# Router stage: a deeper ring for the one-hot tiles, and gate stores spread over the next token tile's activation loop

A Trainium2 kernel in raw Bass, reviewed for correctness before it was run.

## The reference

~~~python
import jax, jax.numpy as jnp
from jax import lax
import numpy as np
D_MODEL = 1024
BATCH = 1
SEQ = 512
DEPTH = 2
CHUNK = 64
Q_BLOCK = 128
EPS = 1e-6
GDN_WIDTH = D_MODEL // 2
GDN_HEAD_DIM = 128
GDN_HEADS = GDN_WIDTH // GDN_HEAD_DIM
CONV_K = 4
FOX_WIDTH = D_MODEL - GDN_WIDTH
FOX_HEAD_DIM = 64
FOX_HEADS = FOX_WIDTH // FOX_HEAD_DIM
MEM_TOKENS = 256
MEM_HEADS = 4
MEM_HEAD_DIM = D_MODEL // MEM_HEADS
PEER_HEADS = 8
PEER_KEYS = 128
PEER_EXPERTS = PEER_KEYS * PEER_KEYS
PEER_QDIM = 256
PEER_HALF = PEER_QDIM // 2
PEER_TOPK = 16
PEER_TOKEN_BLOCK = 128
IN_COLS = 3 * GDN_WIDTH + GDN_WIDTH + 2 * GDN_HEADS + 3 * FOX_WIDTH + FOX_HEADS
kernel_name = "hybrid_gdn_fox_peer_trunk"
def rms_norm(x, gain):
    xf = x.astype(jnp.float32)
    y = xf * lax.rsqrt(jnp.mean(xf * xf, axis=-1, keepdims=True) + EPS)
    return (y * gain.astype(jnp.float32)).astype(x.dtype)
def l2_norm(x):
    xf = x.astype(jnp.float32)
    return xf * lax.rsqrt(jnp.sum(xf * xf, axis=-1, keepdims=True) + EPS)
def causal_depthwise_conv(x, w):
    return lax.conv_general_dilated(x, w.astype(x.dtype), window_strides=(1,),
                                    padding=[(CONV_K - 1, 0)],
                                    dimension_numbers=('NWC', 'WIO', 'NWC'),
                                    feature_group_count=x.shape[-1])
def gated_delta_rule(q, k, v, log_alpha, beta):
    B, T, H, dk = q.shape
    dv = v.shape[-1]
    n = T // CHUNK
    def chunks(a):
        return jnp.swapaxes(a.reshape(B, n, CHUNK, H, *a.shape[3:]), 2, 3)
    q = chunks(q) * (dk ** -0.5)
    k = chunks(k)
    v = chunks(v)
    g = jnp.cumsum(chunks(log_alpha), axis=-1)
    b = chunks(beta)
    causal = jnp.tril(jnp.ones((CHUNK, CHUNK), bool))
    strict = jnp.tril(jnp.ones((CHUNK, CHUNK), bool), -1)
    diff = g[..., :, None] - g[..., None, :]
    decay = jnp.where(causal, jnp.exp(jnp.where(causal, diff, 0.0)), 0.0)
    k_beta = k * b[..., None]
    a = jnp.where(strict, jnp.einsum('bnhik,bnhjk->bnhij', k_beta, k) * decay, 0.0)
    eye = jnp.eye(CHUNK, dtype=jnp.float32)
    t_inv = lax.linalg.triangular_solve(eye + a, jnp.broadcast_to(eye, a.shape),
                                        left_side=True, lower=True)
    w = jnp.einsum('bnhij,bnhjk->bnhik', t_inv, k_beta * jnp.exp(g)[..., None])
    u = jnp.einsum('bnhij,bnhjv->bnhiv', t_inv, v * b[..., None])
    qk = jnp.where(causal, jnp.einsum('bnhik,bnhjk->bnhij', q, k) * decay, 0.0)
    q_dec = q * jnp.exp(g)[..., None]
    k_dec = k * jnp.exp(g[..., -1:] - g)[..., None]
    g_last = jnp.exp(g[..., -1])
    def step(state, inp):
        w_c, u_c, qd_c, kd_c, qk_c, gl_c = inp
        v_new = u_c - jnp.einsum('bhck,bhkv->bhcv', w_c, state)
        o = jnp.einsum('bhck,bhkv->bhcv', qd_c, state) + jnp.einsum('bhij,bhjv->bhiv', qk_c, v_new)
        state = state * gl_c[..., None, None] + jnp.einsum('bhck,bhcv->bhkv', kd_c, v_new)
        return state, o
    xs = tuple(jnp.moveaxis(t, 1, 0) for t in (w, u, q_dec, k_dec, qk, g_last))
    s0 = jnp.zeros((B, H, dk, dv), jnp.float32)
    _, o = lax.scan(step, s0, xs)
    return jnp.swapaxes(jnp.moveaxis(o, 0, 1), 2, 3).reshape(B, T, H, dv)
def forgetting_attention(q, k, v, log_f):
    B, T, H, d = q.shape
    nb = T // Q_BLOCK
    c = jnp.cumsum(log_f, axis=1).transpose(0, 2, 1)
    kh = k.transpose(0, 2, 1, 3)
    vh = v.transpose(0, 2, 1, 3)
    qb = q.transpose(0, 2, 1, 3).reshape(B, H, nb, Q_BLOCK, d).transpose(2, 0, 1, 3, 4)
    cb = c.reshape(B, H, nb, Q_BLOCK).transpose(2, 0, 1, 3)
    pos_k = jnp.arange(T)
    scale = d ** -0.5
    def block(args):
        q_i, c_i, i = args
        pos_q = i * Q_BLOCK + jnp.arange(Q_BLOCK)
        s = jnp.einsum('bhqd,bhkd->bhqk', q_i, kh) * scale + c_i[..., :, None] - c[..., None, :]
        s = jnp.where(pos_k[None, :] <= pos_q[:, None], s, -jnp.inf)
        p = jax.nn.softmax(s, axis=-1)
        return jnp.einsum('bhqk,bhkd->bhqd', p, vh)
    o = lax.map(block, (qb, cb, jnp.arange(nb)))
    return o.transpose(1, 0, 3, 2, 4).reshape(B, T, H, d)
def hybrid_mixer(h, w_in, conv_w, a_log, dt_bias, gdn_out_norm, fox_q_norm, fox_k_norm, fox_f_bias, w_out):
    B, T, _ = h.shape
    f32 = jnp.float32
    proj = h @ w_in
    o1 = 3 * GDN_WIDTH
    o2 = o1 + GDN_WIDTH
    o3 = o2 + GDN_HEADS
    o4 = o3 + GDN_HEADS
    o5 = o4 + 3 * FOX_WIDTH
    gdn_qkv, gdn_gate, gdn_a, gdn_b, fox_qkv, fox_f = jnp.split(proj, [o1, o2, o3, o4, o5], axis=-1)
    gdn_qkv = jax.nn.silu(causal_depthwise_conv(gdn_qkv, conv_w))
    gq, gk, gv = jnp.split(gdn_qkv, 3, axis=-1)
    gq = l2_norm(gq.reshape(B, T, GDN_HEADS, GDN_HEAD_DIM))
    gk = l2_norm(gk.reshape(B, T, GDN_HEADS, GDN_HEAD_DIM))
    gv = gv.reshape(B, T, GDN_HEADS, GDN_HEAD_DIM).astype(f32)
    log_alpha = -jnp.exp(a_log.astype(f32)) * jax.nn.softplus(gdn_a.astype(f32) + dt_bias.astype(f32))
    beta = jax.nn.sigmoid(gdn_b.astype(f32))
    o_gdn = gated_delta_rule(gq, gk, gv, log_alpha, beta)
    o_gdn = rms_norm(o_gdn, gdn_out_norm) * jax.nn.silu(
        gdn_gate.reshape(B, T, GDN_HEADS, GDN_HEAD_DIM).astype(f32))
    fq, fk, fv = jnp.split(fox_qkv, 3, axis=-1)
    fq = rms_norm(fq.reshape(B, T, FOX_HEADS, FOX_HEAD_DIM), fox_q_norm).astype(f32)
    fk = rms_norm(fk.reshape(B, T, FOX_HEADS, FOX_HEAD_DIM), fox_k_norm).astype(f32)
    fv = fv.reshape(B, T, FOX_HEADS, FOX_HEAD_DIM).astype(f32)
    log_f = jax.nn.log_sigmoid(fox_f.astype(f32) + fox_f_bias.astype(f32))
    o_fox = forgetting_attention(fq, fk, fv, log_f)
    y = jnp.concatenate([o_gdn.reshape(B, T, GDN_WIDTH), o_fox.reshape(B, T, FOX_WIDTH)], axis=-1)
    return y.astype(h.dtype) @ w_out
def memory_cross_attention(h, mem, mem_norm, w_mq, w_mkv, mq_norm, mk_norm, w_mo):
    B, T, D = h.shape
    M = mem.shape[1]
    f32 = jnp.float32
    mem_h = rms_norm(mem, mem_norm)
    q = rms_norm((h @ w_mq).reshape(B, T, MEM_HEADS, MEM_HEAD_DIM), mq_norm).astype(f32)
    k, v = jnp.split(mem_h @ w_mkv, 2, axis=-1)
    k = rms_norm(k.reshape(B, M, MEM_HEADS, MEM_HEAD_DIM), mk_norm).astype(f32)
    v = v.reshape(B, M, MEM_HEADS, MEM_HEAD_DIM).astype(f32)
    s = jnp.einsum('bthd,bmhd->bhtm', q, k) * (MEM_HEAD_DIM ** -0.5)
    p = jax.nn.softmax(s, axis=-1)
    o = jnp.einsum('bhtm,bmhd->bthd', p, v).reshape(B, T, D).astype(h.dtype)
    return o @ w_mo
def peer_ffn(h, w_pq, sub_keys, expert_u, expert_v):
    B, T, D = h.shape
    M = B * T
    hf = h.reshape(M, D)
    q = (hf @ w_pq).reshape(M, PEER_HEADS, 2, PEER_HALF)
    s1 = jnp.einsum('mhd,hnd->mhn', q[:, :, 0], sub_keys[0]).astype(jnp.float32)
    s2 = jnp.einsum('mhd,hnd->mhn', q[:, :, 1], sub_keys[1]).astype(jnp.float32)
    v1, i1 = lax.top_k(s1, PEER_TOPK)
    v2, i2 = lax.top_k(s2, PEER_TOPK)
    cand_s = (v1[..., :, None] + v2[..., None, :]).reshape(M, PEER_HEADS, PEER_TOPK * PEER_TOPK)
    cand_i = (i1[..., :, None] * PEER_KEYS + i2[..., None, :]).reshape(M, PEER_HEADS, PEER_TOPK * PEER_TOPK)
    top_s, top_pos = lax.top_k(cand_s, PEER_TOPK)
    idx = jnp.take_along_axis(cand_i, top_pos, axis=-1)
    gate = jax.nn.softmax(top_s, axis=-1)
    nb = M // PEER_TOKEN_BLOCK
    def block(args):
        x_b, idx_b, g_b = args
        u = expert_u[idx_b]
        act = jax.nn.gelu(jnp.einsum('mhkd,md->mhk', u, x_b).astype(jnp.float32))
        return jnp.einsum('mhk,mhkd->md', act * g_b, expert_v[idx_b].astype(jnp.float32))
    y = lax.map(block, (hf.reshape(nb, PEER_TOKEN_BLOCK, D),
                        idx.reshape(nb, PEER_TOKEN_BLOCK, PEER_HEADS, PEER_TOPK),
                        gate.reshape(nb, PEER_TOKEN_BLOCK, PEER_HEADS, PEER_TOPK)))
    return y.reshape(B, T, D).astype(h.dtype)
def setup_inputs(seed: int = 0) -> dict:
    key = jax.random.key(seed)
    ks = jax.random.split(key, 26)
    nrm = jax.random.normal
    D = D_MODEL
    def gain(k, n):
        return 1.0 + 0.02 * nrm(k, (DEPTH, n), jnp.float32)
    dt = jnp.exp(jax.random.uniform(ks[5], (DEPTH, GDN_HEADS), jnp.float32,
                                    minval=np.log(1e-3), maxval=np.log(1e-1)))
    return {
        "x": nrm(ks[0], (BATCH, SEQ, D), jnp.float32),
        "mem": nrm(ks[1], (BATCH, MEM_TOKENS, D), jnp.float32),
        "mix_norm": gain(ks[2], D),
        "w_in": nrm(ks[3], (DEPTH, D, IN_COLS), jnp.float32) * D ** -0.5,
        "conv_w": nrm(ks[4], (DEPTH, CONV_K, 1, 3 * GDN_WIDTH), jnp.float32) * CONV_K ** -0.5,
        "a_log": jnp.log(jax.random.uniform(ks[6], (DEPTH, GDN_HEADS), jnp.float32, minval=1.0, maxval=16.0)),
        "dt_bias": dt + jnp.log(-jnp.expm1(-dt)),
        "gdn_out_norm": gain(ks[7], GDN_HEAD_DIM),
        "fox_q_norm": gain(ks[8], FOX_HEAD_DIM),
        "fox_k_norm": gain(ks[9], FOX_HEAD_DIM),
        "fox_f_bias": 2.0 + 0.5 * nrm(ks[10], (DEPTH, FOX_HEADS), jnp.float32),
        "w_out": nrm(ks[11], (DEPTH, D, D), jnp.float32) * D ** -0.5,
        "xattn_norm": gain(ks[12], D),
        "mem_norm": gain(ks[13], D),
        "w_mq": nrm(ks[14], (DEPTH, D, D), jnp.float32) * D ** -0.5,
        "w_mkv": nrm(ks[15], (DEPTH, D, 2 * D), jnp.float32) * D ** -0.5,
        "mq_norm": gain(ks[16], MEM_HEAD_DIM),
        "mk_norm": gain(ks[17], MEM_HEAD_DIM),
        "w_mo": nrm(ks[18], (DEPTH, D, D), jnp.float32) * D ** -0.5,
        "ffn_norm": gain(ks[19], D),
        "w_pq": nrm(ks[20], (DEPTH, D, PEER_HEADS * PEER_QDIM), jnp.float32) * D ** -0.5,
        "sub_keys": nrm(ks[21], (DEPTH, 2, PEER_HEADS, PEER_KEYS, PEER_HALF), jnp.float32) * PEER_HALF ** -0.5,
        "expert_u": nrm(ks[22], (DEPTH, PEER_EXPERTS, D), jnp.float32) * D ** -0.5,
        "expert_v": nrm(ks[23], (DEPTH, PEER_EXPERTS, D), jnp.float32) * PEER_HEADS ** -0.5,
    }
def reference(x, mem, mix_norm, w_in, conv_w, a_log, dt_bias, gdn_out_norm, fox_q_norm, fox_k_norm,
              fox_f_bias, w_out, xattn_norm, mem_norm, w_mq, w_mkv, mq_norm, mk_norm, w_mo,
              ffn_norm, w_pq, sub_keys, expert_u, expert_v):
    for l in range(DEPTH):
        h = rms_norm(x, mix_norm[l])
        x = x + hybrid_mixer(h, w_in[l], conv_w[l], a_log[l], dt_bias[l], gdn_out_norm[l],
                             fox_q_norm[l], fox_k_norm[l], fox_f_bias[l], w_out[l])
        h = rms_norm(x, xattn_norm[l])
        x = x + memory_cross_attention(h, mem, mem_norm[l], w_mq[l], w_mkv[l], mq_norm[l], mk_norm[l], w_mo[l])
        h = rms_norm(x, ffn_norm[l])
        x = x + peer_ffn(h, w_pq[l], sub_keys[l], expert_u[l], expert_v[l])
    return x
_drawn_inputs = setup_inputs
def setup_inputs(seed=0):
    import zlib
    import numpy as np
    out = dict(_drawn_inputs(seed))
    spreads = {}
    factors = {'xattn_norm': 3.627, 'mem_norm': 3.042, 'mq_norm': 3.55, 'mk_norm': 3.547}
    for name, (base, spread) in spreads.items():
        noise = np.random.default_rng([zlib.crc32(name.encode()), seed]).standard_normal(out[name].shape)
        drawn = base * np.exp(spread * noise) if base else spread * noise
        out[name] = __import__('jax').numpy.asarray(drawn.astype(out[name].dtype))
    for name, factor in factors.items():
        out[name] = (out[name] * factor).astype(out[name].dtype)
    return out
~~~

## The kernel before

This version passed the check below.

Parts that the change does not touch are left out, as marked.

~~~python
import concourse.bass as bass
import numpy as np
from concourse import mybir
from contextlib import ExitStack
P = 128
D = 1024
SEQ = 512
DEPTH = 2
NT = SEQ // P
DC = D // P
CH = 64
GH = 4
FH = 8
FD = 64
MEM = 256
MT = MEM // P
MH = 4
PH = 8
TOPK = 16
CONV_K = 4
NEXP_HI = 128
EPS = 1e-6
N_PAIRS = 11
PAIR_VS, PAIR_OUT, PAIR_MQ, PAIR_MK, PAIR_MV, PAIR_MO, PAIR_PQ = 3, 4, 5, 6, 7, 8, 9
NEG = -1e30
HOT = 4
HOTS = P // HOT
SAVED = 64
U_PER_T = SAVED // NT
U_SPREAD = 4
QUAD = 4
PC = {}
_at = 0
for _name, _n in (("mix", DC), ("xattn", DC), ("mem", DC), ("ffn", DC), ("conv", 12 * CONV_K), ("gdn_out", 1),
                  ("fox_q", 1), ("fox_k", 1), ("mq", 2), ("mk", 2), ("dt", GH), ("a_log", GH), ("f_bias", FH)):
    PC[_name] = _at
    _at += _n
NPAR = _at
LEVELS = 6
NROW = 24
CC = {}
_at = 0
for _name, _n in (("ident", P), ("ones", P), ("tri_chunk", P), ("tri", P), ("strict", P),
                  ("level", LEVELS * P), ("causal", P), ("iota", P), ("row", 2 * NROW - 1), ("row2", 2 * NROW - 2), ("bias", 6)):
    CC[_name] = _at
    _at += _n
NCONST = _at
def constants():
    r = np.arange(P)
    a, b = r[:, None], r[None, :]
    same = (a // CH) == (b // CH)
    c = np.zeros((P, NCONST), np.float32)
# ... lines 53 to 61 left out
    put("causal", np.where(b <= a, 0.0, NEG))
    put("iota", np.broadcast_to(b, (P, P)))
    put("row", np.repeat(np.arange(2 * NROW - 1)[None, :] == NROW - 1, P, axis=0))
    q = np.arange(2 * NROW - 2)[None, :]
    put("row2", np.where(a < FD, q == NROW - 2, q == NROW - 1))
    put("bias", np.broadcast_to(np.array([EPS, 0.0, 0.0, 0.0, 0.0, 0.0]), (P, 6)))
    put_rows = c[0:NROW, CC["bias"]:]
    put_rows[:, 1] = [1.0] * 8 + [1.0 / FD] * 16
    put_rows[:, 2] = [np.log(P ** -0.5)] * 4 + [0.0] * 4 + [np.log(FD ** -0.5)] * 8 + [0.0] * 8
    return c
def trunk_kernel(nc, x, mem, weights, params, consts, keys, expert_u, expert_v, out):
    f32, u32 = mybir.dt.float32, mybir.dt.uint32
    ALU, ACT, AX = mybir.AluOpType, mybir.ActivationFunctionType, mybir.AxisListType
    f32r = mybir.dt.float32r
    gates_dram = nc.dram_tensor("gates_dram", (NEXP_HI, P, SEQ), f32, kind="Internal").ap()
    acts_dram = nc.dram_tensor("acts_dram", (SAVED, P, SEQ), f32, kind="Internal").ap()
    ctx = ExitStack()
    with ctx:
        def sb(name, shape, dt=f32):
            return ctx.enter_context(nc.sbuf_tensor(name, shape, dt))
        def sem(name):
            return ctx.enter_context(nc.semaphore(name))
        X = sb("X", [P, NT, D])
        ARENA = 45096
        WRING = ARENA - 2 * DC * 512
        HT = WRING - DC * SEQ
# ... lines 88 to 93 left out
        PS = ctx.enter_context(nc.psum_tensor("PS", [P, 8, 512], f32))
# ... lines 95 to 114 left out
        def area(name, offset, *dims, dt=f32):
            n = int(np.prod(dims))
            assert offset + n <= ARENA, (name, offset, dims)
            return nc.alloc_sbuf_tensor_at(name, [P, *dims], dt, offset=base + 4 * offset)[:]
        def area_r(name, offset, *dims):
            return area(name, offset, *dims, dt=f32r)
        def along(v, n):
            a = v.shape[1]
            return v.rearrange("p (a o) -> p a o", o=1).to_broadcast([P, a, n])
        def over(v, n):
            b = v.shape[1]
            return v.rearrange("p (o b) -> p o b", o=1).to_broadcast([P, n, b])
        def heads(bank):
            return PS[:, bank, :].rearrange("p (h n) -> p h n", n=P)
        hT = area("hT", HT, DC, SEQ)
        wring = area("wring", WRING, 2, DC, 512)
        hn = area("hn", HT - 3 * D, 2, D)
        junk = area("junk", HT - D, D)
        RW = SEQ + CONV_K - 1
# ... lines 134 to 145 left out
        A = hT[:, 0:4, :]
# ... lines 147 to 163 left out
        gcol = stats[:, 160:176]
        beg = stats[:, 176:192]
        esuf = stats[:, 192:208]
        ccol = stats[:, 208:240]
        glast = sb("glast", [P, GH, SEQ // CH])
        nmax = sb("nmax", [P, 32])
        rsum = sb("rsum", [P, 32])
        rinv = sb("rinv", [P, 32])
        memx = area("memx", 0, MT, D)
        memT = area("memT", 2048, DC, MEM)
        qx = area("qx", 4096, DC, SEQ)
        kx = area("kx", 8192, DC, MEM)
        vx = area("vx", 10240, MT, D)
        xtmp = area("xtmp", 12288, 8, 512)
        h_hi, h_lo = area_r("h_hi", 0, DC, SEQ), area_r("h_lo", 4096, DC, SEQ)
        qp = area("qp", 8192, 16, SEQ)
        keys_sb = area("keys_sb", 16384, 16, P)
        scores = area("scores", 18432, NT, 16 * P)
        hot = area("hot", 8192, 2, 2, HOT * P)
        u_raw = area("u_raw", 10240, 2, DC * P)
        u_hi, u_lo = area_r("u_hi", 12288, 2, DC * P), area_r("u_lo", 14336, 2, DC * P)
        act_ring = area("act_ring", 16384, 2, SEQ)
        picked = area("picked", 17408, 3, P)
        digitf = area("digitf", 17792, 2, P)
        digits = area("digits", 18048, 2, P, dt=u32)
        gstage = area("gstage", 26624, NEXP_HI, P)
        rest = area("rest", 43008, 4, P)
        cand = area("cand", 43520, 2 * P)
        cand2 = area("cand2", 43776, 2 * P)
        v_raw = area("v_raw", 8192, 2, D)
        v_hi, v_lo = area_r("v_hi", 17408, 2 * QUAD, D), area_r("v_lo", 25600, 2 * QUAD, D)
        g_hi, g_lo = area_r("g_hi", 33792, 2 * QUAD, SEQ), area_r("g_lo", 37888, 2 * QUAD, SEQ)
        gate_ring = area("gate_ring", 41984, 2, SEQ)
        saved_ring = area("saved_ring", 43008, 2, SEQ)
        wt_ring = area("wt_ring", 44032, 2, SEQ)
        top = sb("top", [P, 16, TOPK])
        topi = sb("topi", [P, 16, TOPK], u32)
        topf = sb("topf", [P, 16, TOPK])
        best = sb("best", [P, PH, TOPK])
        besti = sb("besti", [P, PH, TOPK], u32)
        pickT = sb("pickT", [P, 3, P])
        x_loaded, const_loaded, out_stored = sem("x_loaded"), sem("const_loaded"), sem("out_stored")
        par_loaded, mem_loaded, keys_loaded = sem("par_loaded"), sem("mem_loaded"), sem("keys_loaded")
# ... lines 207 to 210 left out
        def lsem(name):
            s = sem(name)
            local.append(s)
            return s
        stage_done = lsem("stage_done")
        rstd_ready, hn_ready, transposed, gained = lsem("rstd_ready"), lsem("hn_ready"), lsem("transposed"), lsem("gained")
# ... lines 217 to 238 left out
        h_parts = lsem("h_parts")
        hot_ready, spread_done, spread_stored = lsem("hot_ready"), lsem("spread_done"), lsem("spread_stored")
        bc_done = lsem("bc_done")
        gates_out = lsem("gates_out")
        act_saved = [lsem("act_saved0"), lsem("act_saved1")]
        u_loaded = [lsem("u_loaded0"), lsem("u_loaded1")]
# ... lines 245 to 261 left out
        SCORE_BANKS = (0, 1, 7)
        block = ctx.enter_context(nc.Block())
        @block.sync
        def _(sp):
            sp.dma_start(X[:], x.rearrange("(t p) d -> p t d", p=P)).then_inc(x_loaded, 16)
            with nc.sync.Fori(0, DEPTH) as l:
                w_layer = weights[bass.ds(l, 1)].rearrange("l q s p n -> (l q) s p n")
                with nc.sync.Fori(0, N_PAIRS) as q:
                    for s in range(2):
                        sp.wait_ge(w_free[s], l * N_PAIRS + q + 1)
                        sp.dma_start(wring[:, s].rearrange("p c n -> p (c n)"),
                                     w_layer[bass.ds(q, 1), s].rearrange("q p n -> (q p) n")).then_inc(w_loaded[s], 16)
                u_layer = expert_u[bass.ds(l, 1)].rearrange("l i p n -> (l i) p n")
                v_layer = expert_v[bass.ds(l, 1)].rearrange("l (i p) n -> p (l i) n", p=P)
                def load_u(n, slot):
                    sp.wait_ge(uhi_ready, n + 1)
                    sp.wait_ge(ulo_ready, n + 1)
                    sp.dma_start(u_raw[:, slot], u_layer[bass.ds(n, 1)].rearrange("i p n -> (i p) n")).then_inc(u_loaded[slot], 16)
                sp.wait_ge(stage_done, 4 * (S_PQ + 1))
                with nc.sync.Fori(0, SAVED // 2) as j:
# ... lines 282 to 284 left out
                with nc.sync.Fori(0, SAVED // QUAD) as g:
                    for k in range(2 * QUAD):
# ... lines 287 to 291 left out
                        sp.wait_ge(vlo_ready, g * (2 * QUAD) + k + 1)
                        sp.dma_start(v_raw[:, slot], v_layer[:, bass.ds(tile, 1), :].rearrange("p o n -> p (o n)")).then_inc(v_loaded[slot], 16)
                        sp.wait_ge(wt_ready, g * (2 * QUAD) + k + 1)
                        sp.dma_start(gate_ring[:, slot], gates_dram[bass.ds(tile, 1)].rearrange("i p n -> (i p) n")).then_inc(gate_loaded[slot], 16)
                        if not fresh:
                            sp.dma_start(saved_ring[:, slot], acts_dram[bass.ds(tile, 1)].rearrange("i p n -> (i p) n")).then_inc(saved_loaded[slot], 16)
                sp.wait_ge(stage_done, 4 * (S_PEER + 1))
                layer_end(sp, l)
# ... lines 300 to 302 left out
        def _(pe):
# ... lines 304 to 316 left out
            def channel_tile(bank, s, m, src, n, done):
                for c in range(DC):
                    last = mm(PS[:, bank, 0:n], wring[:, s, c, m * P:(m + 1) * P], src[:, c, 0:n], start=c == 0, stop=c == DC - 1)
                last.then_inc(done, 1)
                return last
            def token_tile(bank_ap, s, src, t, cols, done):
                for c in range(DC):
                    last = mm(bank_ap, src[:, c, t * P:(t + 1) * P], wring[:, s, c, 0:cols], start=c == 0, stop=c == DC - 1)
                last.then_inc(done, 1)
                return last
            def out_projection(l, q, n0):
                for s in range(2):
# ... lines 329 to 333 left out
                for i, lhsT in enumerate(lhsTs):
                    pe.wait_ge(sq_ready, base + i + 1)
                    mm(PS[0:NROW, 0, :], lhsT, squares[:, (base + i) % 2, :], start=i == 0, stop=i == len(lhsTs) - 1).then_inc(ss_done, 1)
            def spread_rows(base, rs_count, heads_of, rows, n=SEQ):
                pe.wait_ge(rs_ready, rs_count)
                for i, lhsTs in enumerate(heads_of):
                    k = base + i
                    if i >= 4:
                        pe.wait_ge(normed, k - 3)
                    part = P // len(lhsTs)
                    for half, lhsT in enumerate(lhsTs):
                        last = mm(PS[half * part:(half + 1) * part, 2 + i % 4, 0:n], lhsT, rows[:, 0:n], start=True, stop=True)
                    last.then_inc(bc_done, 1)
            pe.wait_ge(const_loaded, 16)
            for s in range(2):
                pe.sem_inc(w_free[s], 1)
            with nc.tensor.Fori(0, DEPTH) as l:
                pe.sem_inc(act_done, 2)
                pe.sem_inc(spread_done, 2)
                pe.sem_inc(half_free[0], 1)
                pe.sem_inc(half_free[1], 1)
                norm_transposes(0, NT)
                stage_end(pe, l, S_NORM1)
                with nc.tensor.Fori(0, 3) as q:
                    for s in range(2):
                        weights_ready(l, q, s)
                        for m in range(4):
                            pe.wait_ge(raw_stored, q * 8 + s * 4 + m + 1)
                            channel_tile(s * 4 + m, s, m, hT, SEQ, proj_done)
                        pe.drain().then_inc(w_free[s], 1)
                weights_ready(l, PAIR_VS, 0)
                pe.wait_ge(raw_stored, 8 + 16 + 4)
                for t in range(NT):
                    token_tile(PS[:, t, :], 0, hT, t, 512, proj_done)
                pe.drain().then_inc(w_free[0], 1)
                weights_ready(l, PAIR_VS, 1)
                pe.wait_ge(raw_stored, 8 + 16 + 5)
# ... lines 371 to 375 left out
                spread_rows(0, 1, [[sel(i, NROW)] for i in range(8)]
                            + [[sel(8 + 2 * i + half, NROW, FD) for half in range(2)] for i in range(8)], rows_T[0:NROW, :])
                stage_end(pe, l, S_PREP)
                pe.wait_ge(gate_cols, 1)
                for t in range(NT):
                    la_t, lf_t = la[:, t * GH:(t + 1) * GH], lf[:, t * FH:(t + 1) * FH]
                    mm(PS[:, 0, t * GH:(t + 1) * GH], tri_chunk, la_t, start=True, stop=True)
                    mm(PS[:, 1, t * GH:(t + 1) * GH], strict, la_t, start=True, stop=True)
                    mm(PS[0:GH, 2, t * P:(t + 1) * P], la_t, tri_chunk, start=True, stop=True)
                    for e in range(t + 1):
                        lf_e = lf[:, e * FH:(e + 1) * FH]
                        mm(PS[:, 3, t * FH:(t + 1) * FH], tri if e == t else ones, lf_e, start=e == 0, stop=e == t)
                    for e in range(t + 1):
                        lf_e = lf[:, e * FH:(e + 1) * FH]
                        last = mm(PS[0:FH, 4, t * P:(t + 1) * P], lf_e, tri if e == t else ones, start=e == 0, stop=e == t)
                last.then_inc(cums_done, 1)
                pe.wait_ge(cums_stored, 1)
                for h in range(GH):
                    bank = 5 + h % 3
                    if h >= 3:
                        pe.wait_ge(gb_stored, h - 2)
                    mm(PS[:, bank, :], sel(h, GH), row_T[0:GH, :], start=True, stop=True).then_inc(gb_done, 1)
                stage_end(pe, l, S_GATES)
                for t in range(NT):
# ... lines 400 to 403 left out
                    for h in range(GH):
                        hs = slice(h * P, (h + 1) * P)
                        q_h, k_h, v_h = conv[:, h, ts], conv[:, 4 + h, ts], conv[:, 8 + h, ts]
                        mm(PS[:, b, hs], k_h, k_h, start=True, stop=True)
                        mm(PS[:, b + 1, hs], k_h, q_h, start=True, stop=True)
                        nc.tensor.transpose(PS[:, b + 2, hs], k_h, ident)
                        last = nc.tensor.transpose(PS[:, b + 3, hs], v_h, ident)
# ... lines 411 to 480 left out
                def fox_scores(i):
# ... lines 482 to 486 left out
                    mm(PS[:, bank, 0:n], raw[rows, 16 + h // 2, 3 + t * P:3 + (t + 1) * P],
                       raw[rows, 20 + h // 2, 3:3 + n], start=True, stop=False)
                    mm(PS[:, bank, 0:n], sel(h, FH), crow_T[0:FH, 0:n], start=False, stop=True).then_inc(att_done, 1)
                def fox_values(i):
                    t, h = i // FH, i % FH
# ... lines 492 to 556 left out
                for i in range(MH):
                    pe.wait_ge(normed, 20 + i + 1)
                    mm(PS[:, 2 + i % 4, 0:MEM], sel(i, NROW), xtmp[0:NROW, 5, 0:MEM], start=True, stop=True).then_inc(bc_done, 1)
                stage_end(pe, l, S_XNORM)
                FI = NT * FH
# ... lines 562 to 607 left out
                for t in range(NT):
                    if t >= 2:
                        pe.wait_ge(sc_stored, t - 1)
                    for k in range(16):
                        last = mm(PS[:, 4 * (t % 2) + k // 4, (k % 4) * P:(k % 4 + 1) * P], qp[:, k, t * P:(t + 1) * P], keys_sb[:, k, :],
                                  start=True, stop=True)
                    last.then_inc(sc_done, 1)
                stage_end(pe, l, S_PQ)
                def parts_product(bank_ap, a_hi, a_lo, b_hi, b_lo, first, final):
                    mm(bank_ap, a_hi, b_hi, start=first, stop=False)
                    mm(bank_ap, a_hi, b_lo, start=False, stop=False)
                    return mm(bank_ap, a_lo, b_hi, start=False, stop=final)
                def expert_acts(n, slot):
                    pe.wait_ge(uhi_ready, n + 3)
# ... lines 622 to 627 left out
                    last.then_inc(act_done, 1)
                for t in range(NT):
                    with nc.tensor.Fori(0, (U_PER_T - U_SPREAD) // 2) as j:
                        for slot in range(2):
                            expert_acts(j * 2 + (t * U_PER_T + slot), slot)
                    pe.wait_ge(picks_ready, t + 1)
                    for k in range(3):
                        last = nc.tensor.transpose(PS[:, 4, k * P:(k + 1) * P], picked[:, k, :], ident)
                    last.then_inc(pickT_done, 1)
                    with nc.tensor.Fori(0, U_SPREAD // 2) as j:
                        for slot in range(2):
                            expert_acts(j * 2 + ((t + 1) * U_PER_T - U_SPREAD + slot), slot)
                            for m in range(HOTS // U_SPREAD):
                                step = j * (2 * HOTS // U_SPREAD) + (t * HOTS + slot * (HOTS // U_SPREAD) + m)
                                pe.wait_ge(hot_ready, step + 1)
                                pe.wait_ge(spread_stored, step + 1)
                                for e in range(HOT):
                                    es = slice(e * P, (e + 1) * P)
                                    last = mm(PS[:, 5 + m % 2, es], hot[:, m % 2, 1, es], hot[:, m % 2, 0, es], start=True, stop=True)
                                last.then_inc(spread_done, 1)
                stage_end(pe, l, S_PICK)
                with nc.tensor.Fori(0, SAVED // QUAD) as g:
                    for r in range(QUAD):
                        expert_acts(g * QUAD + (SAVED + r), r % 2)
                    for fresh in range(2):
                        for i in range(2 * NT):
                            t, half = i // 2, i % 2
                            pe.wait_ge(y_added, g * (4 * NT) + fresh * 2 * NT + i + 1)
                            for r in range(QUAD):
                                k = fresh * QUAD + r
                                if i == 0:
                                    pe.wait_ge(vhi_ready, g * (2 * QUAD) + k + 3)
                                    pe.wait_ge(vlo_ready, g * (2 * QUAD) + k + 3)
                                    pe.wait_ge(whi_ready, g * (2 * QUAD) + k + 1)
                                    pe.wait_ge(wlo_ready, g * (2 * QUAD) + k + 3)
                                ts, hs = slice(t * P, (t + 1) * P), slice(half * 512, (half + 1) * 512)
                                last = parts_product(PS[:, 2 + i % 4, :], g_hi[:, k, ts], g_lo[:, k, ts], v_hi[:, k, hs], v_lo[:, k, hs],
                                                     r == 0, r == QUAD - 1)
# ... lines 666 to 670 left out
        def _(act):
# ... lines 672 to 687 left out
            with nc.scalar.Fori(0, DEPTH) as l:
                act.dma_start(par[:], params[bass.ds(l, 1)].rearrange("l p n -> (l p) n")).then_inc(par_loaded, 16)
                act.wait_ge(par_loaded, l * 16 + 16)
                act.sem_inc(raw_stored, 8)
                act.sem_inc(gelu_done, 2)
                act.sem_inc(uhi_ready, 2)
                act.sem_inc(vhi_ready, 2)
                act.sem_inc(spread_stored, 2)
                rstd(0, X, NT)
                stage_end(act, l, S_NORM1)
                with nc.scalar.Fori(0, 3) as q:
                    for b in range(8):
                        act.wait_ge(proj_done, q * 8 + b + 1)
                        fn(raw[:, bass.ds(q * 8 + b, 1), 3:RW].rearrange("p o n -> p (o n)"), PS[:, b, :], ACT.Copy).then_inc(raw_stored, 1)
                for t in range(NT):
                    act.wait_ge(proj_done, 24 + t + 1)
# ... lines 704 to 811 left out
                FI = NT * FH
# ... lines 813 to 843 left out
                for t in range(NT):
                    act.wait_ge(sc_done, t + 1)
                    fn(scores[:, t, :], PS[:, 4 * (t % 2):4 * (t % 2) + 4, :].rearrange("p b n -> p (b n)"), ACT.Copy).then_inc(sc_stored, 1)
                stage_end(act, l, S_PQ)
                def split_u(n, half_n, slot):
                    act.wait_ge(u_loaded[slot], half_n * 16 + 16)
                    act.wait_ge(act_done, n + 1)
                    fn(u_hi[:, slot, :], u_raw[:, slot, :], ACT.Copy).then_inc(uhi_ready, 1)
                def gelu(n, slot):
                    act.wait_ge(act_done, n + 3)
                    fn(act_ring[:, slot, :], PS[:, slot, :], ACT.Gelu_apprx_tanh).then_inc(gelu_done, 1)
                def gelu_saved(n, half_n, slot, first=False):
                    if not first:
                        act.wait_ge(act_saved[slot], half_n * 16)
                    gelu(n, slot)
                    act.wait_ge(gelu_done, n + 3)
                    act.dma_start(acts_dram[bass.ds(n, 1)].rearrange("i p n -> (i p) n"), act_ring[:, slot]).then_inc(act_saved[slot], 16)
                def acts_pair(j, first=False, second=False):
                    split_u(j * 2, j, 0)
                    if not first:
                        gelu_saved(j * 2 - 1, j - 1, 1, second)
                    split_u(j * 2 + 1, j, 1)
                    gelu_saved(j * 2, j, 0, first)
                for t in range(NT):
                    j0 = t * U_PER_T // 2
                    pairs = (U_PER_T - U_SPREAD) // 2
                    if t == 0:
                        acts_pair(0, first=True)
                        acts_pair(1, second=True)
                    with nc.scalar.Fori(2 if t == 0 else 0, pairs) as j:
                        acts_pair(j + j0)
                    act.wait_ge(gate_diff, t + 1)
                    fn(picked[:, 2, :], picked[:, 2, :], ACT.Exp).then_inc(gate_exp, 1)
                    act.wait_ge(pickT_done, t + 1)
                    fn(pickT[:, 0:3, :].rearrange("p k n -> p (k n)"), PS[:, 4, 0:3 * P], ACT.Copy).then_inc(pickT_stored, 1)
                    if t:
                        act.wait_ge(gates_out, 64 * t)
                    with nc.scalar.Fori(0, U_SPREAD // 2) as j:
                        for slot in range(2):
                            jj = j + (j0 + pairs)
                            if slot == 0:
                                split_u(jj * 2, jj, 0)
                                gelu_saved(jj * 2 - 1, jj - 1, 1)
                            else:
                                split_u(jj * 2 + 1, jj, 1)
                                gelu_saved(jj * 2, jj, 0)
                            for m in range(HOTS // U_SPREAD):
                                step = j * (2 * HOTS // U_SPREAD) + (slot * (HOTS // U_SPREAD) + m)
                                act.wait_ge(spread_done, step + (t * HOTS + 3))
                                fn(gstage[:, :, bass.ds(step * HOT, HOT)],
                                   PS[:, 5 + m % 2, :].rearrange("p (e i) -> p i e", i=P), ACT.Copy).then_inc(spread_stored, 1)
                    act.wait_ge(spread_stored, 2 + (t + 1) * HOTS)
                    for i in range(0, NEXP_HI, 32):
                        act.dma_start(gates_dram[i:i + 32, :, t * P:(t + 1) * P].rearrange("i j t -> j i t"),
                                      gstage[:, i:i + 32, :]).then_inc(gates_out, 16)
                gelu_saved(SAVED - 1, SAVED // 2 - 1, 1)
                act.wait_ge(gates_out, 64 * NT)
                for slot in range(2):
                    act.wait_ge(act_saved[slot], 16 * SAVED // 2)
                stage_end(act, l, S_PICK)
                with nc.scalar.Fori(0, SAVED // QUAD) as g:
                    def split_v(k):
                        act.wait_ge(v_loaded[k % 2], g * (16 * QUAD) + 16 * (k // 2) + 16)
                        act.wait_ge(half_free[k // QUAD], g + 1)
                        fn(v_hi[:, k, :], v_raw[:, k % 2, :], ACT.Copy).then_inc(vhi_ready, 1)
                    def split_w(k):
                        act.wait_ge(wt_ready, g * (2 * QUAD) + k + 3)
                        act.wait_ge(half_free[k // QUAD], g + 1)
                        fn(g_hi[:, k, :], wt_ring[:, k % 2, :], ACT.Copy).then_inc(whi_ready, 1)
                    def split_fresh_u(r):
                        split_u(g * QUAD + (SAVED + r), g * (QUAD // 2) + (SAVED + r) // 2, r % 2)
                    def gelu_fresh(r):
                        act.wait_ge(wt_ready, g * (2 * QUAD) + (QUAD + r + 1 if r >= 2 else r + 1))
                        gelu(g * QUAD + (SAVED + r), r % 2)
                    split_fresh_u(0)
# ... lines 919 to 942 left out
        def _(dve):
            v = nc.vector
            def norm(base, src, tiles, gain, dst):
                def evacuate(t):
                    k = base + t
                    dve.wait_ge(transposed, k + 1)
                    for half in range(2):
                        last = v.tensor_tensor(dst[:, 4 * half:4 * half + 4, t * P:(t + 1) * P], heads(2 * (k % 2) + half),
                                               along(par[:, PC[gain] + 4 * half:PC[gain] + 4 * half + 4], P), ALU.mult)
                    last.then_inc(gained, 1)
                for t in range(tiles):
                    k = base + t
                    dve.wait_ge(rstd_ready, k + 1)
                    if k >= 2:
                        dve.wait_ge(transposed, k - 1)
                    v.tensor_scalar(hn[:, k % 2, :], src[:, t, :], rstd_col[:, k:k + 1], None, ALU.mult).then_inc(hn_ready, 1)
                    if t:
                        evacuate(t - 1)
# ... lines 961 to 977 left out
            with nc.vector.Fori(0, DEPTH) as l:
# ... lines 979 to 1023 left out
                def apply_qk(i, rs):
# ... lines 1025 to 1027 left out
                    else:
                        v.scalar_tensor_tensor(x_i, x_i, pcol("fox_q" if i < 12 else "fox_k"), rs, ALU.mult, ALU.mult).then_inc(normed, 1)
                norm_items(0, qk_items, apply_qk, tmp[:, 0:2, :])
                stage_end(dve, l, S_PREP)
# ... lines 1032 to 1099 left out
                for i in range(NT * FH):
# ... lines 1101 to 1109 left out
                    dve.drain()
                    v.tensor_reduce(nmax[:, i:i + 1], s_i[:, 0:n], AX.X, ALU.max, negate=True).then_inc(max_ready, 1)
                    if i % FH == 2 and t:
                        fox_close(t - 1)
# ... lines 1114 to 1139 left out
                FI = NT * FH
                def mem_normalise(i):
# ... lines 1142 to 1144 left out
                    dve.drain()
                    v.tensor_scalar(p_i, p_i, rinv[:, i:i + 1], None, ALU.mult).then_inc(prob_ready, 1)
                for i in range(NT * MH):
                    dve.wait_ge(att_done, FI + i + 1)
                    v.tensor_reduce(nmax[:, i:i + 1], PS[:, SCORE_BANKS[i % 3], 0:MEM], AX.X, ALU.max, negate=True)
                    dve.drain()
                    v.tensor_scalar(nmax[:, i:i + 1], nmax[:, i:i + 1], (2 * P) ** -0.5, None, ALU.mult).then_inc(max_ready, 1)
                    if i:
                        mem_normalise(i - 1)
# ... lines 1154 to 1172 left out
                for t in range(NT):
                    for k in range(16):
                        top16(scores[:, t, k * P:(k + 1) * P], rest[:, k % 4, :], top[:, k, :], topi[:, k, :])
                    dve.drain()
                    v.tensor_copy(topf[:], topi[:])
# ... lines 1178 to 1183 left out
                    flat = besti[:].rearrange("p h k -> p (h k)")
                    v.tensor_scalar(digits[:, 0, :], flat, 4, None, ALU.logical_shift_right)
                    v.tensor_scalar(digits[:, 1, :], flat, 15, None, ALU.bitwise_and)
                    if t:
                        dve.wait_ge(pickT_done, t)
# ... lines 1189 to 1193 left out
                    for side in range(2):
                        side_hot = scores[:, t, :].rearrange("p (k a) -> p k a", a=TOPK)
                        v.tensor_tensor(side_hot, along(digitf[:, side, :], TOPK), over(iota[:, 0:TOPK], P), ALU.is_equal)
                        dve.drain()
                        for h in range(PH):
                            v.tensor_tensor(side_hot[:, h * TOPK:(h + 1) * TOPK, :], side_hot[:, h * TOPK:(h + 1) * TOPK, :],
                                            over(topf[:, 2 * h + side, :], TOPK), ALU.mult)
                        dve.drain()
                        v.tensor_reduce(picked[:, side, :], side_hot, AX.X, ALU.add)
                        dve.drain()
                    dve.wait_ge(gate_exp, t + 1)
                    gate = picked[:, 2, :].rearrange("p (h k) -> p h k", k=TOPK)
                    v.tensor_reduce(rsum[:, 0:PH], gate, AX.X, ALU.add)
                    dve.drain()
                    v.reciprocal(rinv[:, 0:PH], rsum[:, 0:PH])
                    dve.drain()
                    v.tensor_tensor(gate, gate, along(rinv[:, 0:PH], TOPK), ALU.mult)
                    dve.drain().then_inc(picks_ready, 1)
                    dve.wait_ge(pickT_stored, t + 1)
                    with v.Fori(0, HOTS // 2) as j:
                        for half in range(2):
                            dve.wait_ge(spread_done, j * 2 + (t * HOTS + half + 1))
                            for e in range(HOT):
                                es = slice(e * P, (e + 1) * P)
                                hi_key, lo_key, gate_col = (pickT[:, k, bass.ds(j * (2 * HOT) + half * HOT + e, 1)] for k in range(3))
                                v.tensor_scalar(hot[:, half, 0, es], iota, hi_key, gate_col, ALU.is_equal, ALU.mult)
                                last = v.tensor_scalar(hot[:, half, 1, es], iota, lo_key, None, ALU.is_equal)
                            last.then_inc(hot_ready, 1)
                stage_end(dve, l, S_PICK)
                with v.Fori(0, SAVED // QUAD) as g:
                    def gated_acts(k):
                        fresh, r, slot = k // QUAD, k % QUAD, k % 2
                        dve.wait_ge(gate_loaded[slot], g * (16 * QUAD) + 16 * (k // 2) + 16)
                        if fresh:
                            dve.wait_ge(gelu_done, g * QUAD + (SAVED + r + 3))
                        else:
                            dve.wait_ge(saved_loaded[slot], g * (8 * QUAD) + 16 * (r // 2) + 16)
                        dve.wait_ge(wlo_ready, g * (2 * QUAD) + k + 1)
                        src = act_ring if fresh else saved_ring
                        v.tensor_tensor(wt_ring[:, slot, :], src[:, slot, :], gate_ring[:, slot, :], ALU.mult).then_inc(wt_ready, 1)
                    def low_part(k):
                        dve.wait_ge(whi_ready, g * (2 * QUAD) + k + 1)
                        v.tensor_tensor(g_lo[:, k, :], wt_ring[:, k % 2, :], g_hi[:, k, :].bitcast(f32), ALU.subtract).then_inc(wlo_ready, 1)
                    gated_acts(0)
                    for k in range(1, 2 * QUAD):
# ... lines 1239 to 1241 left out
                    for i in range(4 * NT):
                        t, half = (i % (2 * NT)) // 2, i % 2
                        dve.wait_ge(y_done, g * (4 * NT) + i + 1)
                        xs = X[:, t, half * 512:(half + 1) * 512]
                        v.tensor_tensor(xs, PS[:, 2 + i % 4, :], xs, ALU.add).then_inc(y_added, 1)
                stage_end(dve, l, S_PEER)
                layer_end(dve, l)
        @block.gpsimd
        def _(pool):
            g = nc.gpsimd
            pool.wait_ge(const_loaded, 16)
            with g.Fori(0, DEPTH) as l:
                pool.sem_inc(ulo_ready, 2)
                pool.sem_inc(vlo_ready, 2)
                stage_end(pool, l, S_NORM1)
                g.memset(raw[:, 0:12, 0:CONV_K - 1], 0.0).then_inc(pad_zeroed, 1)
# ... lines 1258 to 1260 left out
                for t in range(NT):
                    cols = slice(t * GH, (t + 1) * GH)
                    def grid(i):
                        return tmp[:, i, :].rearrange("p (h n) -> p h n", n=P)
                    g.tensor_tensor(grid(4), gb[:, :, t * P:(t + 1) * P], along(gcol[:, cols], P), ALU.subtract)
                    g.tensor_tensor(grid(5), over(strict, GH), along(beta[:, cols], P), ALU.mult)
                    pool.drain()
                    g.tensor_scalar(tmp[:, 0, :], tmp[:, 4, :], 0.0, None, ALU.max)
                    g.tensor_scalar(tmp[:, 1, :], tmp[:, 4, :], 0.0, None, ALU.min)
                    pool.drain().then_inc(diff_ready, 1)
                    if t:
# ... lines 1272 to 1293 left out
                for k in (S_OUT1, S_NORM2, S_XPROJ, S_XNORM, S_XATT, S_OUT2, S_NORM3):
                    stage_end(pool, l, k)
                pool.dma_start(keys_sb.rearrange("p k n -> p (k n)"), keys[bass.ds(l, 1)].rearrange("l p n -> (l p) n")).then_inc(keys_loaded, 16)
                stage_end(pool, l, S_PQ)
                def split_u(n, slot):
# ... lines 1299 to 1322 left out
def kernel(**inputs):
# ... lines 1324 to 1332 left out
    for l in range(DEPTH):
# ... lines 1334 to 1344 left out
        pars.append(_np.concatenate([
            col(a["mix_norm"][l]), col(a["xattn_norm"][l]), col(a["mem_norm"][l]), col(a["ffn_norm"][l]), conv,
            col(a["gdn_out_norm"][l]), col(_np.tile(a["fox_q_norm"][l], 2)), col(_np.tile(a["fox_k_norm"][l], 2)),
# ... lines 1348 to 1356 left out
    for name, v in arrays.items():
        v = _np.ascontiguousarray(v)
        feeds[f"in_{name}"] = v
        args.append(nc.dram_tensor(f"in_{name}", v.shape, _mybir.dt.from_np(v.dtype), kind="ExternalInput").ap())
    out = nc.dram_tensor("out", (SEQ, D), _mybir.dt.float32, kind="ExternalOutput").ap()
# ... lines 1362 to 1365 left out
~~~

## The change

The change lets the Vector engine run up to four steps ahead of the PE when it builds the one-hot operands that scatter gates into the dense grid. The two extra slots reuse the token tile's own `scores` rows, which are dead once its picks are made. It also moves the four gate stores of a token tile out of the end of that tile and issues them one per trip among the next tile's activation pairs, so that they no longer queue ahead of the activation stores in one burst. The last tile's stores are issued after the loop.

~~~diff
--- before.py
+++ after.py
@@ -24,8 +24,9 @@
 PAIR_VS, PAIR_OUT, PAIR_MQ, PAIR_MK, PAIR_MV, PAIR_MO, PAIR_PQ = 3, 4, 5, 6, 7, 8, 9
 NEG = -1e30
 HOT = 4
 HOTS = P // HOT
+GATE_CHUNKS = 4
 SAVED = 64
 U_PER_T = SAVED // NT
 U_SPREAD = 4
 QUAD = 4
@@ -178,9 +179,11 @@
         h_hi, h_lo = area_r("h_hi", 0, DC, SEQ), area_r("h_lo", 4096, DC, SEQ)
         qp = area("qp", 8192, 16, SEQ)
         keys_sb = area("keys_sb", 16384, 16, P)
         scores = area("scores", 18432, NT, 16 * P)
-        hot = area("hot", 8192, 2, 2, HOT * P)
+        hot_own = area("hot", 8192, 2, 2, HOT * P)
+        def hot(t, s):
+            return hot_own[:, s] if s < 2 else scores[:, t, (s - 2) * 2 * HOT * P:(s - 1) * 2 * HOT * P].rearrange("p (k n) -> p k n", k=2)
         u_raw = area("u_raw", 10240, 2, DC * P)
         u_hi, u_lo = area_r("u_hi", 12288, 2, DC * P), area_r("u_lo", 14336, 2, DC * P)
         act_ring = area("act_ring", 16384, 2, SEQ)
         picked = area("picked", 17408, 3, P)
@@ -348,9 +351,9 @@
             for s in range(2):
                 pe.sem_inc(w_free[s], 1)
             with nc.tensor.Fori(0, DEPTH) as l:
                 pe.sem_inc(act_done, 2)
-                pe.sem_inc(spread_done, 2)
+                pe.sem_inc(spread_done, 4)
                 pe.sem_inc(half_free[0], 1)
                 pe.sem_inc(half_free[1], 1)
                 norm_transposes(0, NT)
                 stage_end(pe, l, S_NORM1)
@@ -642,9 +645,9 @@
                                 pe.wait_ge(hot_ready, step + 1)
                                 pe.wait_ge(spread_stored, step + 1)
                                 for e in range(HOT):
                                     es = slice(e * P, (e + 1) * P)
-                                    last = mm(PS[:, 5 + m % 2, es], hot[:, m % 2, 1, es], hot[:, m % 2, 0, es], start=True, stop=True)
+                                    last = mm(PS[:, 5 + m % 2, es], hot(t, m % 4)[:, 1, es], hot(t, m % 4)[:, 0, es], start=True, stop=True)
                                 last.then_inc(spread_done, 1)
                 stage_end(pe, l, S_PICK)
                 with nc.tensor.Fori(0, SAVED // QUAD) as g:
                     for r in range(QUAD):
@@ -863,22 +866,30 @@
                     if not first:
                         gelu_saved(j * 2 - 1, j - 1, 1, second)
                     split_u(j * 2 + 1, j, 1)
                     gelu_saved(j * 2, j, 0, first)
+                def gates_store(t, i):
+                    n = NEXP_HI // GATE_CHUNKS
+                    act.dma_start(gates_dram[bass.ds(i * n, n), :, t * P:(t + 1) * P].rearrange("i j t -> j i t"),
+                                  gstage[:, bass.ds(i * n, n), :]).then_inc(gates_out, 16)
                 for t in range(NT):
                     j0 = t * U_PER_T // 2
                     pairs = (U_PER_T - U_SPREAD) // 2
                     if t == 0:
                         acts_pair(0, first=True)
                         acts_pair(1, second=True)
-                    with nc.scalar.Fori(2 if t == 0 else 0, pairs) as j:
+                    else:
+                        with nc.scalar.Fori(0, GATE_CHUNKS) as j:
+                            gates_store(t - 1, j)
+                            acts_pair(j + j0)
+                    with nc.scalar.Fori(2 if t == 0 else GATE_CHUNKS, pairs) as j:
                         acts_pair(j + j0)
                     act.wait_ge(gate_diff, t + 1)
                     fn(picked[:, 2, :], picked[:, 2, :], ACT.Exp).then_inc(gate_exp, 1)
                     act.wait_ge(pickT_done, t + 1)
                     fn(pickT[:, 0:3, :].rearrange("p k n -> p (k n)"), PS[:, 4, 0:3 * P], ACT.Copy).then_inc(pickT_stored, 1)
                     if t:
-                        act.wait_ge(gates_out, 64 * t)
+                        act.wait_ge(gates_out, 16 * GATE_CHUNKS * t)
                     with nc.scalar.Fori(0, U_SPREAD // 2) as j:
                         for slot in range(2):
                             jj = j + (j0 + pairs)
                             if slot == 0:
@@ -888,17 +899,16 @@
                                 split_u(jj * 2 + 1, jj, 1)
                                 gelu_saved(jj * 2, jj, 0)
                             for m in range(HOTS // U_SPREAD):
                                 step = j * (2 * HOTS // U_SPREAD) + (slot * (HOTS // U_SPREAD) + m)
-                                act.wait_ge(spread_done, step + (t * HOTS + 3))
+                                act.wait_ge(spread_done, step + (t * HOTS + 5))
                                 fn(gstage[:, :, bass.ds(step * HOT, HOT)],
                                    PS[:, 5 + m % 2, :].rearrange("p (e i) -> p i e", i=P), ACT.Copy).then_inc(spread_stored, 1)
                     act.wait_ge(spread_stored, 2 + (t + 1) * HOTS)
-                    for i in range(0, NEXP_HI, 32):
-                        act.dma_start(gates_dram[i:i + 32, :, t * P:(t + 1) * P].rearrange("i j t -> j i t"),
-                                      gstage[:, i:i + 32, :]).then_inc(gates_out, 16)
+                for i in range(GATE_CHUNKS):
+                    gates_store(NT - 1, i)
                 gelu_saved(SAVED - 1, SAVED // 2 - 1, 1)
-                act.wait_ge(gates_out, 64 * NT)
+                act.wait_ge(gates_out, 16 * GATE_CHUNKS * NT)
                 for slot in range(2):
                     act.wait_ge(act_saved[slot], 16 * SAVED // 2)
                 stage_end(act, l, S_PICK)
                 with nc.scalar.Fori(0, SAVED // QUAD) as g:
@@ -1209,16 +1219,16 @@
                     dve.drain()
                     v.tensor_tensor(gate, gate, along(rinv[:, 0:PH], TOPK), ALU.mult)
                     dve.drain().then_inc(picks_ready, 1)
                     dve.wait_ge(pickT_stored, t + 1)
-                    with v.Fori(0, HOTS // 2) as j:
-                        for half in range(2):
-                            dve.wait_ge(spread_done, j * 2 + (t * HOTS + half + 1))
+                    with v.Fori(0, HOTS // 4) as j:
+                        for k in range(4):
+                            dve.wait_ge(spread_done, j * 4 + (t * HOTS + k + 1))
                             for e in range(HOT):
                                 es = slice(e * P, (e + 1) * P)
-                                hi_key, lo_key, gate_col = (pickT[:, k, bass.ds(j * (2 * HOT) + half * HOT + e, 1)] for k in range(3))
-                                v.tensor_scalar(hot[:, half, 0, es], iota, hi_key, gate_col, ALU.is_equal, ALU.mult)
-                                last = v.tensor_scalar(hot[:, half, 1, es], iota, lo_key, None, ALU.is_equal)
+                                hi_key, lo_key, gate_col = (pickT[:, r, bass.ds(j * (4 * HOT) + k * HOT + e, 1)] for r in range(3))
+                                v.tensor_scalar(hot(t, k)[:, 0, es], iota, hi_key, gate_col, ALU.is_equal, ALU.mult)
+                                last = v.tensor_scalar(hot(t, k)[:, 1, es], iota, lo_key, None, ALU.is_equal)
                             last.then_inc(hot_ready, 1)
                 stage_end(dve, l, S_PICK)
                 with v.Fori(0, SAVED // QUAD) as g:
                     def gated_acts(k):
~~~

## The check

The check is the build for the chip, then a run in the instruction-level simulator with its race detector on. The run must end, and the outputs must be finite and agree with the reference within bounds. The ways it can end:

A. it passes
B. a data race: two accesses to the same memory (SBUF, PSUM or DRAM) that nothing orders, a PSUM bank conflict among them
C. a semaphore race: a wait that different increments can meet, or an increment or clear that is not ordered with a wait and can change what the wait sees
D. deadlock or hang: instructions wait on each other for ever, whether the build finds the cycle, the simulator stops, or the run times out
E. NaN or inf turns up in an output or on the way
F. wrong values: finite, but they differ from the reference by more than the check allows
G. a read of memory that was never written or still holds another tile's data, or an access out of bounds
H. the build refuses the kernel: no space, an operand or instruction that the hardware rules do not allow, or a check of the builder such as low-precision accumulation
I. the chip stops the program with an error

## The review, before the run

**Extra `hot` slots (least trusted on memory).** `hot(t, s)` for s = 2, 3 maps to `scores[:, t, 0:1024]` and `scores[:, t, 1024:2048]`. Each is viewed as 2 x 512, the shape of `hot_own[:, s]`.
- Earlier users of `scores[:, t]` in this stage are DVE's own: `top16`, then `side_hot`. The last `tensor_reduce(picked...)` is followed by `dve.drain()`, with more drains before the hot loop.
- At t+1 DVE touches only `scores[:, t+1]`, so PE may still be reading slots of tile t.
- Arena words 18432..26624 meet `act_ring`, `picked` and `digits` nowhere; those end at 18304.
- `v_hi` (17408..25600) and `v_lo` (from 25600) do overlap. `v_lo[0]` is exactly slot 3 of t = 3. ACT writes `v_hi` only after `stage_end(act, l, S_PICK)`. The code that writes `v_lo` is not shown, but a residual of `v_hi` must follow that write.
- Every slot is fully written (4 x 128 columns, both sides) before `hot_ready` rises.

**`spread_done`.** The head start is now 4.
- DVE step s waits for s+1, so steps 0..3 are free. Step 4 needs 5, which is PE step 0 complete on the same slot. At t = 1, step 32 needs 33, which is step 28, also slot 0.
- PE uses `m % 4`. Its step is a multiple of 8 plus m, so this equals DVE's `k`.
- ACT waits `step + (t * HOTS + 5)`, which is 4 plus the finished step. A leftover 3 would have let ACT read PSUM early; it was changed.
- DVE runs 8 x 4 = 32 steps per tile, PE 2 x 2 x 8 and ACT the same. Column `j*16 + k*4 + e` equals step*4 + e.

**PSUM.** Banks remain `5 + m % 2`. PE still waits `spread_stored >= step + 1` with a head start of 2, so step s-2 has been evacuated. The deeper SBUF ring does not deepen the PSUM ring. The Trainium skill's "PSUM — Partial Sum Buffer" says two engines in one bank and quadrant collide; these two waits keep them apart.

**`gstage` against the delayed stores.** `act.wait_ge(spread_stored, 2 + (t + 1) * HOTS)` stays inside the t loop. Tile t's ACT writes have therefore landed before any store of t is issued in tile t+1.
- ACT next writes `gstage` after `wait_ge(gates_out, 16 * GATE_CHUNKS * t)`. By then exactly 4t stores have been issued, worth 64t. The wait is for the full total, never a partial count that a later DMA could fill. "DMA: Bandwidth & Descriptors" in the Trainium skill warns about that case.
- Tiles 0..2 are stored during t = 1..3 and tile 3 after the loop: 16 stores, 256 = `16 * GATE_CHUNKS * NT`. That wait precedes S_PICK's end, hence `g_hi` over `gstage` and the reload of `gates_dram`.

**Loop trips on ACT.** `pairs` is 6. At t = 0 there are pairs 0 and 1, then 2..5. Otherwise 0..3 carry stores, then `Fori(4, 6)`. With two spread pairs that is 8 pairs per tile, as PE and SP expect. The stores add no wait, so they add no cycle between engines.

**Build.** `gates_store` uses a register offset on both sides, including `gstage[:, bass.ds(i * n, n), :]` in SBUF. Shown DMAs had register offsets on DRAM only, while ACT copies already index `gstage` by register. This is the least certain spot for the builder. The offset is in a free dimension, maximum 96 + 32 = 128, and partitions stay in dim 0. Plain integers in `bass.ds` already occur through `acts_pair(0, first=True)`. Each store is 4096 runs of 512 bytes, as before.

**Names and numerics.** The generator variable was renamed to `r`, so `k` there is the slot. `t` is a Python integer on PE and DVE. dtypes, matmul operands and summation order are unchanged.

Chances: A 89, B 3, C 1, D 2, E 0.5, F 1, G 0.5, H 2.5, I 0.5.

Forecast: A

## The result

The version passed the check.

## Which parts matter

Each of these was run through the same check:

- the change without its part at lines 880 to 892 (from `act.wait_ge(gates_out, 64 * t)`) of the kernel before: failed with a data race ("PsumBankConflict: PSUM bank conflict (core 0): PE WRITE(PS) and the earlier Activation READ(PS) both use PSUM bank 5, partitions 0-31, and nothing orders them: the earlier instruction is Activation instruction #348 and engine PE is only synchronized with Activation instructions through #345. Two engines may not access one 2048-byte PSUM bank within the same 32-partition quadrant at the same time, reads included and whether or not their bytes overlap (here partitions 0-127 on Activation and 0-127 on PE): the bank is one single-ported RAM per partition and")

## Why

**The ACT wait on `spread_done` is the part a run decided.** The PE's head start on that semaphore went from 2 to 4 with `pe.sem_inc(spread_done, 4)`. A value of N therefore means that N - 4 spread steps have completed.

ACT's wait moved with it, from `step + (t * HOTS + 3)` to `step + (t * HOTS + 5)`. Write s for `step + t * HOTS`. With 5, ACT reads the PSUM bank of step s only when s + 1 steps are complete, so step s itself is written.

With the old 3 and the new head start, only s - 1 steps need be complete, so ACT may read a step's bank before that step is written. The wait that guards PE's write of step s against ACT's reads of the bank is `pe.wait_ge(spread_stored, step + 1)`. That semaphore has a head start of 2, so the wait covers ACT's work through step s - 2. Nothing then orders ACT's early read of step s against PE's write of it.

The run without that part failed in this way: a PE write and an earlier Activation read, both on bank 5. Bank 5 serves the even values of `m` in `PS[:, 5 + m % 2, ...]`. The same part also rewrites `64 * t` as `16 * GATE_CHUNKS * t`. With `GATE_CHUNKS = 4` the two are equal, so the 5 is what matters.

**The one-hot ring.** Its depth is 4 and so is the head start. DVE at step s waits for s + 1, which means that s - 3 steps are complete and the previous use of the slot, step s - 4, has been read. PE selects `m % 4`. Each group of eight `m` values starts at a multiple of 8, so PE and DVE agree on the slot. A head start above the ring depth would let DVE overwrite a slot that PE still reads (not run). A head start left at 2 beside ACT's new 5 would make ACT's step 0 wait for three PE steps, while PE's third waits for ACT's step 0: a deadlock (not run).

**Slots in `scores[:, t]`.** Slots 2 and 3 lie in columns 0..1023 and 1024..2047 of token tile t. The last earlier use in the stage is DVE's own `tensor_reduce(picked[:, side, :], side_hot, ...)`, and `dve.drain()` follows it. The next tile's `side_hot` uses another row of `scores`, so PE may still be reading tile t's slots. The later overlap with `v_hi` and `v_lo` falls beyond the end of S_PICK. The code that writes `v_lo` is left out, so that side rests on the pass.

**Deferred gate stores.** `act.wait_ge(spread_stored, 2 + (t + 1) * HOTS)` still closes each tile, so `gstage` is complete before its stores are issued in the next tile. The next writes to `gstage` come after `act.wait_ge(gates_out, 16 * GATE_CHUNKS * t)`. At that point exactly 4t stores have been issued, worth 64t, so the wait covers all of them. Tile 3's stores follow the loop, and the wait for 256 comes before `stage_end(act, l, S_PICK)`. Omitting the last group would leave that wait 64 short (not run).

**Trip counts.** `pairs` is 6. Tiles 1 to 3 run `Fori(0, 4)` with stores and then `Fori(4, 6)`. Tile 0 runs pairs 0 and 1 and then `Fori(2, 6)`. Every activation pair is still run once.

**What the evidence does not settle.** Only one part was left out in a run. The `scores` reuse and the deferred stores have no run of their own, and no timing is shown.

## On a chip

The pass does not show whether the deeper ring or the spread-out stores save time on a chip; no timing is shown, and the skill's DMA page says that DMAs from every issuing engine share the same 16 DMA engines. Nothing shown is a chip run, so the ordering of PE and ACT on banks 5 and 6 there rests on the code's semaphore counts.

## The review in hindsight

The forecast was right. The step that a run bears out is the recount of `spread_done`: "ACT waits `step + (t * HOTS + 5)`, which is 4 plus the finished step. A leftover 3 would have let ACT read PSUM early; it was changed." The run without that part failed by exactly this path, on a bank used for the spread. The review also kept the PSUM ring of 2 apart from the SBUF ring of 4, which is why PE's own wait needed no change.

Trust was lowest in the `scores` slots and in the register offset on `gstage` in a DMA. The build accepted the second, and the one part shown to be decisive was the count on `spread_done`.

## What to carry to other kernels

When a semaphore's head start changes, list every engine that waits on it and recompute each constant. Here a producer refilling a ring and a consumer reading results shared one semaphore, and the run with the consumer's old constant ended in a PSUM bank conflict. A deeper operand ring in SBUF does not deepen the PSUM ring behind it, so check the two rings with separate counts.
